# A change to a kernel

A Trainium2 kernel in raw Bass. Each change is traced through the code before it is run; then its result is given, and at the end why.

## The inputs

From the reference program:

~~~python
D_MODEL = 1024
BATCH = 1
SEQ = 256
DEPTH = 2
N_MIXERS = 2
N_CONV_LAYERS = (DEPTH + 1) // 2
N_LRU_LAYERS = DEPTH // 2
CONF_KERNEL = 31
D_RNN = D_MODEL
LRU_HEADS = 4
LRU_HEAD_DIM = D_RNN // LRU_HEADS
LRU_CONV = 4
LRU_C = 8.0
N_GROUPS = 4
EXPERTS_PER_GROUP = 8
N_EXPERTS = N_GROUPS * EXPERTS_PER_GROUP
TOP_K = 2
D_EXPERT = 512
ROW_BLOCK = 256
EPS = 1e-6
kernel_name = "hybrid_conformer_rglru_hmoe_adaln"
~~~

The reference program's inputs, by name, type and shape:

~~~text
x: float32 [1, 256, 1024]
c: float32 [1, 1024]
ada_w: float32 [2, 1024, 6144]
ada_b: float32 [2, 6144]
norm1_g: float32 [2, 1024]
norm2_g: float32 [2, 1024]
cm_w1: float32 [1, 1024, 2048]
cm_b1: float32 [1, 2048]
cm_dw: float32 [1, 31, 1024]
cm_dwb: float32 [1, 1024]
cm_ln_g: float32 [1, 1024]
cm_ln_b: float32 [1, 1024]
cm_w2: float32 [1, 1024, 1024]
cm_b2: float32 [1, 1024]
rg_wy: float32 [1, 1024, 1024]
rg_by: float32 [1, 1024]
rg_wx: float32 [1, 1024, 1024]
rg_bx: float32 [1, 1024]
rg_cw: float32 [1, 4, 1024]
rg_cb: float32 [1, 1024]
rg_wa: float32 [1, 4, 256, 256]
rg_ba: float32 [1, 4, 256]
rg_wi: float32 [1, 4, 256, 256]
rg_bi: float32 [1, 4, 256]
rg_lambda: float32 [1, 1024]
rg_wo: float32 [1, 1024, 1024]
rg_bo: float32 [1, 1024]
moe_wg: float32 [2, 1024, 4]
moe_bg: float32 [2, 4]
moe_wr: float32 [2, 1024, 32]
moe_br: float32 [2, 32]
moe_w_gate: float32 [2, 32, 1024, 512]
moe_w_up: float32 [2, 32, 1024, 512]
moe_w_down: float32 [2, 32, 512, 1024]
fin_ada_w: float32 [1024, 2048]
fin_ada_b: float32 [2048]
fin_g: float32 [1024]
~~~

## The kernel

This version passes the check below. Parts that the changes do not touch are left out, as marked.

~~~python
from contextlib import ExitStack
import concourse.bass as bass
from concourse import mybir
F32 = mybir.dt.float32
I32 = mybir.dt.int32
ALU = mybir.AluOpType
ACT = mybir.ActivationFunctionType
AX = mybir.AxisListType
P = 128
T = 256
TT = T // P
D = 1024
DC = D // P
EPS = 1e-6
TAPS = 31
LTAPS = 4
HEADS = 4
NG, NE = 4, 32
# ... lines 19 to 21 left out
SLOTS = 64
NSUB = P // SLOTS
MAXB = NE + (2 * T - NE) // SLOTS
MAXP = -(-MAXB // NSUB)
BIG = 1e30
GELU_A, GELU_B = 0.044715, 1.5957691216057308
PAR_A = {"n1": 0, "n2": 16, "fin": 32, "b1": 40, "dwb": 56, "lng": 64, "lnb": 72, "b2": 80, "c": 88}
PAR_B = {"by": 128, "bx": 136, "cb": 144, "ba": 152, "bi": 160, "lam": 168, "bo": 176, "cw": 184}
PAR_ADA = 256
# ... lines 31 to 33 left out
def dw_col(k, c):
    r = k * DC + c
    return PAR_DW + (r if r < DW_ROWS else P + r - DW_ROWS)
class Link:
    def __init__(self, eng, sem, base=0):
        self.eng, self.sem, self.base, self.n = eng, sem, base, 0
# ... lines 40 to 43 left out
def trunk(nc, x, c, ada_w, ada_b, norm1_g, norm2_g, cm_w1, cm_b1, cm_dw, cm_dwb, cm_ln_g, cm_ln_b,
# ... lines 45 to 48 left out
    with ctx:
        def sb(name, shape, dt=F32):
            return ctx.enter_context(nc.sbuf_tensor(name, shape, dt))
        def sem(name):
            return ctx.enter_context(nc.semaphore(name))
        ps = ctx.enter_context(nc.psum_tensor("ps", [P, 8, 512], F32))
        wbuf = sb("wbuf", [P, 24 * 1024])
        adabuf = sb("adabuf", [P, 2, 4, D])
        wab = sb("wab", [P, 2, HEADS, 2, 256])
        X = sb("X", [P, DC, T])
        H = sb("H", [P, DC, T])
        B = sb("B", [P, DC, T])
        C = sb("C", [P, DC, T])
# ... lines 62 to 68 stand in the diff
        brow = sb("brow", [1, 2, NG + NE])
        cb32 = sb("cb32", [P, DC, 32])
        rs = sb("rs", [P, T])
        gs = sb("gs", [P, DC])
        small = sb("small", [P, 8, DC])
        ident = sb("ident", [P, P])
        onesd = sb("onesd", [P, P])
        ones = sb("ones", [P, P])
        upper = sb("upper", [P, P])
        sel = sb("sel", [P, 1])
# ... lines 79 to 81 left out
        blk = sb("blk", [P, 2 * MAXP])
# ... lines 83 to 86 left out
        cnt = sb("cnt", [P, 4, NE])
        cmp3 = C[:, 0:5, :].rearrange("p c t -> p (c t)").rearrange("p (b e) -> p b e", e=NE)
# ... lines 89 to 96 stand in the diff
                              for i in range(3))
        scat = sg[:, 0, :]
        w1 = wbuf[:, 0:16384].rearrange("p (k n) -> p k n", k=DC)
        w2 = wbuf[:, 16384:24576].rearrange("p (k n) -> p k n", k=DC)
        rgw = [wbuf[:, i * 8192:(i + 1) * 8192].rearrange("p (k n) -> p k n", k=DC) for i in range(3)]
        vconf = V[:, :].rearrange("p (c t) -> p c t", c=DC)
# ... lines 103 to 110 left out
        xin = wbuf[:, 0:TT * D].rearrange("p (a d) -> p a d", a=TT)
# ... lines 112 to 114 left out
        s_x = sem("s_x")
# ... lines 116 to 118 left out
        s_wx, s_wy, s_wo, s_wab = sem("s_wx"), sem("s_wy"), sem("s_wo"), sem("s_wab")
# ... lines 120 to 124 left out
        dve_link = sem("dve_link")
        sel_ready = sem("sel_ready")
# ... lines 127 to 140 stand in the diff
        gb_ready = sem("gb_ready")
        mixer_read = sem("mixer_read")
        ux_mm, ux_ready, u_ready = sem("ux_mm"), sem("ux_ready"), sem("u_ready")
        q_mm, q_ready, g_in, g_sig, y_ready = sem("q_mm"), sem("q_ready"), sem("g_in"), sem("g_sig"), sem("y_ready")
        gate_mm, rg_ready, ta_ready, nk_in, nk_exp, nk_ln, nk_ready = (sem(n) for n in (
            "gate_mm", "rg_ready", "ta_ready", "nk_in", "nk_exp", "nk_ln", "nk_ready"))
        hs_ready = sem("hs_ready")
# ... lines 148 to 165 left out
        moe = [Moe(0), Moe(1)]
        def pcol(off, n=1):
            return par[:, off:off + n]
        def mcol(part, ch):
            return mod[:, part * DC + ch:part * DC + ch + 1]
# ... lines 171 to 174 left out
        def conv(g, link, ch, done):
            acc = B[:, ch, :]
            link(g.tensor_scalar(acc, vconf[:, ch, 0:T], pcol(dw_col(0, ch)), pcol(PAR_A["dwb"] + ch),
                                 ALU.mult, ALU.add))
            for k in range(1, TAPS):
                ins = g.scalar_tensor_tensor(out=acc, in0=vconf[:, ch, k:k + T], scalar=pcol(dw_col(k, ch)),
                                             in1=acc, op0=ALU.mult, op1=ALU.add)
                if k < TAPS - 1:
                    link(ins)
                else:
                    ins.then_inc(done, 1)
        block = ctx.enter_context(nc.Block())
        @block.sync
        def _(sp):
            def ada_load(part):
                src = ada_src(part).rearrange("(k p) n -> p k n", p=P)
                for h in range(2):
                    sp.wait_ge(ada_used, 2 * part + h + 1)
# ... lines 193 to 234 stand in the diff
                sp.dma_start(out[0, a * P:(a + 1) * P, :], htok[:, a, :]).then_inc(s_out, 16)
            sp.wait_ge(s_out, 16 * TT)
        @block.gpsimd
        def _(pool):
# ... lines 239 to 246 left out
            g.memset(onesd[:], 1.0 / D).then_inc(consts, 1)
            kw = dict(allow_small_or_imprecise_dtypes=True)
            g.iota(iota0[:], [[1, P]], base=0, channel_multiplier=0, **kw).then_inc(consts, 1)
            g.iota(iota1[:], [[1, P]], base=P, channel_multiplier=0, **kw).then_inc(consts, 1)
            g.iota(rev[:], [[-1, NE]], base=NE, channel_multiplier=0, **kw).then_inc(consts, 1)
# ... lines 252 to 257 stand in the diff
                link(g.tensor_tensor(sg[:, :, :], y, y, ALU.mult))
                link(g.tensor_scalar(sg[:, :, :], sg[:, :, :], GELU_A, 1.0, ALU.mult, ALU.add))
# ... lines 260 to 264 left out
        def _(act):
# ... lines 266 to 290 left out
                act.dma_start(wgr[:, l, :, NG:], moe_wr[l].rearrange("(k p) g -> p k g", p=P)).then_inc(s_router, 16)
            act.dma_start(brow[0:1, :, 0:NG], moe_bg.rearrange("(a l) g -> a l g", a=1)).then_inc(s_router, 16)
# ... lines 293 to 313 stand in the diff
                for n in range(DC):
                    act.wait_ge(o_mm, (k * DC + n) // 2 + 1)
                    if n == 0:
# ... lines 317 to 325 stand in the diff
            act.wait_ge(nk_exp, 2)
            a.activation(small[:, 5, :], small[:, 4, :], ACT.Ln).then_inc(nk_ln, 1)
            for m in range(DC):
                act.wait_ge(glu_mm, m + 1)
                if m >= 2:
# ... lines 331 to 349 stand in the diff
                act.wait_ge(ge_in, 2 * l + 2)
                a.activation(r1[:, 7, :], r1[:, 5, :], ACT.Exp).then_inc(ge_ready, 1)
            def tokens(l):
                act.wait_ge(ht_mm, 2 * l + 2)
                a.activation(htok[:, 1, :], ps[:, 2:4, :].rearrange("p b n -> p (b n)"), ACT.Copy).then_inc(ht_act, 1)
            def experts(l):
                m = moe[l]
                act.wait_ge(route_ready, l + 1)
                passes = act.value_load(tab[0:1, 0:1], min_val=1, max_val=MAXP)
                act.wait_ge(m.gath, 1)
                a.activation(xg[:, 0:4, :], ps[:, 6, :].rearrange("p (k s) -> p k s", k=4), ACT.Copy).then_inc(m.xga, 1)
                act.wait_ge(m.dnd, 1)
                act.sem_inc(m.dna, 1)
                with act.Fori(0, passes) as i:
                    act.wait_ge(m.used[1], i + 2)
                    act.wait_ge(m.hid, i + 1)
                    a.activation(sigb, ps[:, 4, :], ACT.Sigmoid).then_inc(m.sig, 1)
                    act.wait_ge(m.gath, i + 2)
                    a.activation(xg[:, 0:4, :], ps[:, 6, :].rearrange("p (k s) -> p k s", k=4), ACT.Copy).then_inc(m.xga, 1)
                    act.wait_ge(m.ht_mm, i + 1)
                    a.activation(hidT, ps[:, 4, :].rearrange("p (c s) -> p c s", c=FC), ACT.Copy).then_inc(m.ht, 1)
                    act.wait_ge(m.used[5], i + 2)
# ... lines 372 to 389 stand in the diff
            for h in range(HEADS):
                act.wait_ge(gate_mm, h + 1)
                act.wait_ge(u_ready, DC)
                for j in range(2):
                    n = 2 * h + j
                    a.activation(Dd[:, n, :], ps[:, 2 * (h % 2), j * T:(j + 1) * T], ACT.Sigmoid,
                                 bias=pcol(PAR_B["ba"] + n)).then_inc(rg_ready, 1)
                    a.activation(vflat[:, n, :], ps[:, 2 * (h % 2) + 1, j * T:(j + 1) * T], ACT.Sigmoid,
                                 bias=pcol(PAR_B["bi"] + n)).then_inc(rg_ready, 1)
            act.wait_ge(nk_ready, 1)
            act.wait_ge(rg_ready, 4 * HEADS)
            for n in range(DC):
                a.activation(H[:, n, :], Dd[:, n, :], ACT.Tanh, scale=small[:, 2, n:n + 1]).then_inc(ta_ready, 1)
                act.wait_ge(ta_ready, 2 * n + 1)
                a.activation(Dd[:, n, :], Dd[:, n, :], ACT.Exp, scale=small[:, 2, n:n + 1]).then_inc(ta_ready, 1)
# ... lines 405 to 419 stand in the diff
        def _(dve):
            v = nc.vector
            link = Link(dve, dve_link)
            def bc(t):
# ... lines 424 to 429 stand in the diff
                v.tensor_copy(par[:, i * P:i * P + PAR_TILES[i]],
                              ps[:, 4 + n % 4, 0:PAR_TILES[i]]).then_inc(par_ready, 1)
            dve.wait_ge(csig, 1)
# ... lines 433 to 472 stand in the diff
            v.tensor_tensor(small[:, 2, :], lam, small[:, 4, :], ALU.max).then_inc(nk_in, 1)
            link(v.tensor_scalar(small[:, 6, :], small[:, 4, :], 0.0, None, ALU.max))
            dve.wait_ge(nk_exp, 1)
            v.tensor_scalar(small[:, 4, :], small[:, 3, :], 1.0, None, ALU.add).then_inc(nk_exp, 1)
# ... lines 477 to 488 left out
            for m in range(DC):
# ... lines 490 to 514 stand in the diff
            def route(l):
# ... lines 516 to 562 left out
                link(v.tensor_tensor(cnt[:, 3, :], cnt[:, 2, :], cnt[:, 1, :], ALU.subtract))
                link(v.tensor_tensor(cmp3[:, :, :], cnt[:, 2, :].rearrange("p (o e) -> p o e", o=1).to_broadcast([P, 2 * MAXP, NE]),
# ... lines 565 to 572 stand in the diff
                for a in range(TT):
                    link(v.scalar_tensor_tensor(out=r32[:, 5, a, :], in0=cnt[:, 3, :], scalar=float(SLOTS),
# ... lines 575 to 578 left out
            def experts(l):
# ... lines 580 to 602 left out
                with dve.Fori(0, passes) as i:
# ... lines 604 to 617 left out
                    dve.wait_ge(m.used[3], i + 2)
# ... lines 619 to 622 left out
                    v.tensor_copy(scat[:, :], ps[:, 5, 0:T]).then_inc(m.sc, 1)
# ... lines 624 to 645 stand in the diff
                link(v.tensor_scalar(acc, vlru[:, n, 0:T], pcol(PAR_B["cw"] + n), pcol(PAR_B["cb"] + n),
                                     ALU.mult, ALU.add))
                for k in range(1, LTAPS):
                    ins = v.scalar_tensor_tensor(out=acc, in0=vlru[:, n, k:k + T], scalar=pcol(PAR_B["cw"] + k * DC + n),
# ... lines 650 to 664 left out
            for h in range(HEADS):
                two = slice(2 * h, 2 * h + 2)
                t = H[:, two, :]
                dve.wait_ge(b_ready, h + 1)
                link(v.tensor_tensor(t, t, vflat[:, two, :], ALU.mult))
                link(v.tensor_tensor(t, t, C[:, two, :], ALU.mult))
# ... lines 671 to 684 stand in the diff
        def _(pe):
            mm = nc.tensor.matmul
# ... lines 687 to 692 stand in the diff
                if q == 4:
# ... lines 694 to 711 stand in the diff
                        for j in range(4):
                            last = mm(ps[32 * j:32 * j + 32, 6 + n, :], cb32[:, 4 * h + j, :],
# ... lines 714 to 769 stand in the diff
                           start=(k == 0), stop=False, **kw)
                    last = mm(ps[:, 5, a * (NG + NE):(a + 1) * (NG + NE)], ones[0:1, :], brow[0:1, l, :],
                              start=False, stop=True, **kw)
                last.then_inc(lg_mm, 1)
                for a in range(TT):
                    for ch in range(DC):
# ... lines 776 to 781 stand in the diff
                mm(ps[:, 5, P + NE:P + 2 * NE], ones[:], mask[:, 0, :], start=True, stop=False, **kw)
                mm(ps[:, 5, P + NE:P + 2 * NE], upper[:], mask[:, 1, :], start=False, stop=True, **kw)
                mm(ps[:, 5, P + 2 * NE:P + 3 * NE], ones[:], mask[:, 0, :], start=True, stop=False, **kw)
                mm(ps[:, 5, P + 2 * NE:P + 3 * NE], ones[:], mask[:, 1, :], start=False, stop=True, **kw).then_inc(rank_mm, 1)
            def experts(l):
# ... lines 787 to 798 left out
                def scatter():
                    for ch in range(DC):
# ... lines 801 to 806 stand in the diff
                    mm(ps[:, b, :], scat[:, 0:P], htok[:, 0, 0:512], start=True, stop=False, **kw)
                pe.wait_ge(route_ready, l + 1)
                passes = pe.value_load(tab[0:1, 0:1], min_val=1, max_val=MAXP)
                with pe.Fori(0, passes) as i:
                    pe.wait_ge(m.xga, i + 1)
                    pe.wait_ge(m.xgd, i + 1)
                    pe.wait_ge(m.sc, i + 1)
# ... lines 814 to 820 stand in the diff
                                last = mm(ps[SLOTS * j:SLOTS * (j + 1), bank, :],
                                          xg[:, 4 * h + k, SLOTS * j:SLOTS * (j + 1)], wbuf[:, o:o + F],
                                          start=(h == 0 and k == 0), stop=(h == 1 and k == 3), **kw)
                        last.then_inc(m.used[ph], 1)
# ... lines 825 to 837 left out
                    pe.wait_ge(m.xga, i + 2)
# ... lines 839 to 845 stand in the diff
                                    o = ((4 + h) * NSUB + j) * 2048 + k * D + n * 512
# ... lines 847 to 849 left out
                        last.then_inc(m.used[4 + h], 1)
                pe.wait_ge(m.sc, passes + 1)
                pe.wait_ge(m.dna, passes + 1)
                pe.wait_ge(m.dnd, passes + 1)
                scatter().then_inc(m.y, 1)
            route(0)
            experts(0)
# ... lines 857 to 871 stand in the diff
                if h < 2:
# ... lines 873 to 875 left out
                for w in range(2):
                    for j in range(2):
                        for k in range(2):
# ... lines 879 to 905 stand in the diff
        "moe_w_up", "moe_w_down", "fin_ada_w", "fin_ada_b", "fin_g"]
def kernel(**inputs):
    import numpy as _np
# ... lines 909 to 915 stand in the diff
        arrays[f"in_{name}"] = a
# ... lines 917 to 921 left out
~~~

## The check

Each version is built for the chip and then run in the instruction-level simulator with its race detector on. The run must end, and the outputs must be finite and agree with the reference within bounds. A version can fail by a data race, a semaphore race, a deadlock, NaN or inf, wrong values, a read of memory that it has not written, or a refusal by the build. The simulator fills memory that was never written with NaN and refuses most reads of bytes that still belong to an earlier tile.

## Change 1, to the kernel above

~~~diff
--- before.py
+++ after.py
@@ -62,7 +62,9 @@
         Dd = sb("Dd", [P, DC, T])
         V = sb("V", [P, DC * (T + TAPS - 1)])
         sg = sb("sg", [P, 2, T])
-        rowsum = wab[:, 0, 0:2, :, :].rearrange("p h i j -> p (h i j)")
+        rowsum = sb("rowsum", [P, D])
+        modraw = sb("modraw", [P, 14 * DC])
+        diag = sb("diag", [P, NDIAG, P])
         par = sb("par", [P, 5 * P])
         mod = sb("mod", [P, 14 * DC])
         wgr = sb("wgr", [P, 2, DC, NG + NE])
@@ -89,8 +91,8 @@
         dflat = Dd[:, :, :].rearrange("p c t -> p (c t)")
         r32 = dflat[:, 0:6 * TT * NE].rearrange("p (i a e) -> p i a e", i=6, a=TT)
         dfree = 6 * TT * NE
-        tabf = sb("tabf", [P, 2 * MAXP + 1])
-        tab = sb("tab", [1, 2 * MAXP + 4], I32)
+        tabf = sb("tabf", [P, 4 * MAXP])
+        tab = sb("tab", [1, 4 * MAXP + 2], I32)
         gslot = sb("gslot", [P, 2, TT])
         gw = sb("gw", [P, 2, TT])
         pick, gate1, gate2 = (dflat[:, dfree + i * TT * P:dfree + (i + 1) * TT * P].rearrange("p (a s) -> p a s", a=TT)
@@ -127,14 +129,15 @@
         par_mm, par_ready = sem("par_mm"), sem("par_ready")
         x_mm, x_ready = sem("x_mm"), sem("x_ready")
         csig, cact = sem("csig"), sem("cact")
-        rows_ready, cols_mm, mod_ready = sem("rows_ready"), sem("cols_mm"), sem("mod_ready")
+        rows_ready, cols_mm, cols_ready, mod_ready = sem("rows_ready"), sem("cols_mm"), sem("cols_ready"), sem("mod_ready")
         sq_ready, ms_mm, xn_ready, h_ready = sem("sq_ready"), sem("ms_mm"), sem("xn_ready"), sem("h_ready")
         gs_ready = sem("gs_ready")
         inv_ready, root_ready, ln_inv, ln_root = sem("inv_ready"), sem("root_ready"), sem("ln_inv"), sem("ln_root")
         b2_ready, b_ready = sem("b2_ready"), sem("b_ready")
         glu_mm, sg_ready, v_ready = sem("glu_mm"), sem("sg_ready"), sem("v_ready")
         pad_ready = sem("pad_ready")
-        conv_dve = sem("conv_dve")
+        conv_dve, conv_mm, conv_pe = sem("conv_dve"), sem("conv_mm"), sem("conv_pe")
+        diag_ready, diag_used = sem("diag_ready"), sem("diag_used")
         mean_mm, cen_ready, csq_ready, var_mm, z_ready = sem("mean_mm"), sem("cen_ready"), sem("csq_ready"), sem("var_mm"), sem("z_ready")
         zs_ready, act_in = sem("zs_ready"), sem("act_in")
         o_mm, o_ready = sem("o_mm"), sem("o_ready")
@@ -193,42 +196,72 @@
                     sp.dma_start(adabuf[:, h, :, :], src[:, 4 * h:4 * h + 4, :]).then_inc(ada_landed[h], 16)
             def rows(w):
                 return w.rearrange("(k p) n -> p k n", p=P)
+            def experts_src(l):
+                return [w[l].rearrange("e (p k) f -> (e p) (k f)", p=P) for w in (moe_w_gate, moe_w_up, moe_w_down)]
+            def guess(l, matrix):
+                for h in range(2):
+                    for j in range(NSUB):
+                        slot = (2 * matrix + h) * NSUB + j
+                        sp.dma_start(wbuf[:, slot * 2048:(slot + 1) * 2048],
+                                     experts_src(l)[matrix][j * P:(j + 1) * P, h * 2048:(h + 1) * 2048]
+                                     ).then_inc(moe[l].landed[slot], 16)
             sp.dma_start(xin, x[0].rearrange("(a p) d -> p a d", p=P)).then_inc(s_x, 16)
-            for part in range(2):
-                ada_load(part)
-            sp.wait_ge(x_mm, 1)
+            ada_load(0)
+            ada_load(1)
+            sp.wait_ge(x_mm, DC // 2)
             sp.dma_start(w1, rows(cm_w1[0])).then_inc(s_w1, 16)
+            ada_load(2)
             sp.dma_start(w2, rows(cm_w2[0])).then_inc(s_w2, 16)
-            for part in range(2, 8):
-                ada_load(part)
+            ada_load(3)
+            ada_load(4)
+            sp.wait_ge(glu_mm, DC)
+            guess(0, 0)
+            guess(0, 1)
+            ada_load(5)
+            ada_load(6)
+            ada_load(7)
+            sp.wait_ge(o_mm, DC // 2)
+            guess(0, 2)
             def experts(l):
                 m = moe[l]
-                gsrc = moe_w_gate[l].rearrange("e (p k) f -> (e p) (k f)", p=P)
-                usrc = moe_w_up[l].rearrange("e (p k) f -> (e p) (k f)", p=P)
-                dsrc = moe_w_down[l].rearrange("e (p k) d -> (e p) (k d)", p=P)
                 sp.wait_ge(route_ready, l + 1)
                 passes = sp.value_load(tab[0:1, 0:1], min_val=1, max_val=MAXP)
-                nblk = sp.value_load(tab[0:1, 1:2], min_val=1, max_val=MAXB)
                 with sp.Fori(0, passes) as i:
                     ids = [sp.value_load(tab[0:1, bass.ds(i * NSUB + j + 2, 1)], min_val=0, max_val=NE - 1)
                            for j in range(NSUB)]
+                    load = [sp.value_load(tab[0:1, bass.ds(i * NSUB + j + 2 + 2 * MAXP, 1)], min_val=0, max_val=1)
+                            for j in range(NSUB)]
                     for ph in range(6):
-                        src, h = (gsrc, usrc, dsrc)[ph // 2], ph % 2
+                        src, h = experts_src(l)[ph // 2], ph % 2
                         sp.wait_ge(m.used[ph], i + 1)
                         for j in range(NSUB):
                             slot = ph * NSUB + j
                             dst = wbuf[:, slot * 2048:(slot + 1) * 2048]
+                            sp.wait_ge(m.landed[slot], (i + 1) * 16)
                             sp.dma_start(dst, src[bass.ds(ids[j] * P, P), h * 2048:(h + 1) * 2048],
-                                         cond=(i * NSUB + j < nblk)).then_inc(m.landed[slot], 16)
-            experts(0)
-            sp.wait_ge(moe[0].y, 1)
-            for w, s, i in ((rg_wx, s_wx, 0), (rg_wy, s_wy, 1), (rg_wo, s_wo, 2)):
+                                         cond=(load[j] > 0)).then_inc(m.landed[slot], 16)
+                return passes
+            passes = experts(0)
+            for i, (w, s) in enumerate(((rg_wx, s_wx), (rg_wy, s_wy), (rg_wo, s_wo))):
+                sp.wait_ge(moe[0].used[2 * i], passes + 1)
+                sp.wait_ge(moe[0].used[2 * i + 1], passes + 1)
                 sp.dma_start(rgw[i], rows(w[0])).then_inc(s, 16)
-                if i == 1:
+                if i == 0:
                     for n, g in enumerate((rg_wa, rg_wi)):
                         sp.dma_start(wab[:, n, :, :, :], g[0].rearrange("h (i p) j -> p h i j", p=P)).then_inc(s_wab, 16)
-            for part in range(8, 14):
-                ada_load(part)
+                if i == 1:
+                    ada_load(8)
+            ada_load(9)
+            sp.wait_ge(ux_mm, DC // 2)
+            guess(1, 0)
+            ada_load(10)
+            sp.wait_ge(q_mm, DC // 2)
+            guess(1, 1)
+            ada_load(11)
+            ada_load(12)
+            ada_load(13)
+            sp.wait_ge(o_mm, DC)
+            guess(1, 2)
             experts(1)
             for a in range(TT):
                 sp.wait_ge((ht_dve, ht_act)[a], 3)
@@ -252,6 +285,11 @@
             g.iota(blk[:], [[1, 2 * MAXP]], base=0, channel_multiplier=0, **kw).then_inc(consts, 1)
             g.iota(thr[:], [[SLOTS, T // SLOTS]], base=0, channel_multiplier=0, **kw).then_inc(consts, 1)
             g.memset(vconf[:, :, 0:TAPS - 1], 0.0).then_inc(pad_ready, 1)
+            pool.wait_ge(par_ready, 5)
+            for n, (ch, k) in enumerate((ch, k) for ch in PE_CHUNKS for k in range(TAPS)):
+                if n >= NDIAG:
+                    pool.wait_ge(diag_used, n - NDIAG + 1)
+                g.tensor_scalar(diag[:, n % NDIAG, :], ident[:], pcol(dw_col(k, ch)), None, ALU.mult).then_inc(diag_ready, 1)
             for q in range(DC // 2):
                 y = B[:, 2 * q:2 * q + 2, :]
                 pool.wait_ge(q_ready, 2 * q + 2)
@@ -293,21 +331,21 @@
             act.dma_start(brow[0:1, :, NG:], moe_br.rearrange("(a l) g -> a l g", a=1)).then_inc(s_router, 16)
             act.wait_ge(par_ready, 1)
             a.activation(small[:, 0, :], pcol(PAR_A["c"], DC), ACT.Sigmoid).then_inc(csig, 1)
-            def ada_rows(part):
+            def ada(part):
                 act.wait_ge(ada_used, 2 * part + 4)
-                if part >= 1:
-                    act.wait_ge(cols_mm, part)
                 a.activation(rowsum[:, :], ps[:, 6:8, :].rearrange("p b n -> p (b n)"), ACT.Copy).then_inc(rows_ready, 1)
-            def norm(k, src, sh_part):
-                act.wait_ge(x_ready, k + 1)
-                if k == 0:
-                    act.wait_ge(x_ready, 1)
-                a.activation(H[:, :, :], X[:, :, :], ACT.Square).then_inc(sq_ready, 1)
+                act.wait_ge(cols_mm, part + 1)
+                a.activation(modraw[:, part * DC:(part + 1) * DC], ps[:, 6, 0:DC], ACT.Copy).then_inc(cols_ready, 1)
+            def norm_stats(k):
+                for ch in range(DC):
+                    act.wait_ge(x_ready, k * DC + ch + 1)
+                    a.activation(H[:, ch, :], X[:, ch, :], ACT.Square).then_inc(sq_ready, 1)
                 act.wait_ge(inv_ready, k + 1)
                 a.activation(rs[:, :], rs[:, :], ACT.Sqrt).then_inc(root_ready, 1)
-                act.wait_ge(xn_ready, k + 1)
+            def norm_out(k, sh_part):
                 act.wait_ge(gs_ready, k + 1)
                 for ch in range(DC):
+                    act.wait_ge(xn_ready, (k * DC + ch) // 2 + 1)
                     a.activation(H[:, ch, :], H[:, ch, :], ACT.Identity, bias=mcol(sh_part, ch),
                                  scale=gs[:, ch:ch + 1]).then_inc(h_ready, 1)
             def out_proj(k, g1_part):
@@ -317,9 +355,10 @@
                         act.wait_ge(gb_ready, k + 1)
                     a.activation(C[:, n, :], ps[:, n // 2, (n % 2) * T:(n % 2 + 1) * T], ACT.Identity,
                                  bias=small[:, 1, n:n + 1], scale=mcol(g1_part, n)).then_inc(o_ready, 1)
-            for part in range(2):
-                ada_rows(part)
-            norm(0, X, 0)
+            norm_stats(0)
+            ada(0)
+            ada(1)
+            norm_out(0, 0)
             act.wait_ge(par_ready, 5)
             act.wait_ge(nk_in, 1)
             a.activation(small[:, 3, :], small[:, 2, :], ACT.Exp, scale=-1.0).then_inc(nk_exp, 1)
@@ -331,19 +370,27 @@
                     act.wait_ge(v_ready, m - 1)
                 a.activation(sg[:, m % 2, :], ps[:, m % 4, T:2 * T], ACT.Sigmoid,
                              bias=pcol(PAR_A["b1"] + DC + m)).then_inc(sg_ready, 1)
-                for part in ADA_AFTER.get(m, ()):
-                    ada_rows(part)
-            act.wait_ge(cen_ready, 1)
-            a.activation(Dd[:, :, :], C[:, :, :], ACT.Square).then_inc(csq_ready, 1)
+                if m == 2:
+                    ada(2)
+            for n, ch in enumerate(PE_CHUNKS):
+                act.wait_ge(conv_mm, n + 1)
+                a.activation(B[:, ch, :], ps[:, 5, 0:T], ACT.Identity, bias=pcol(PAR_A["dwb"] + ch)).then_inc(conv_pe, 1)
+            ada(3)
+            ada(4)
+            for q in range(DC // 2):
+                act.wait_ge(cen_ready, q + 1)
+                a.activation(Dd[:, 2 * q:2 * q + 2, :], C[:, 2 * q:2 * q + 2, :], ACT.Square).then_inc(csq_ready, 1)
             act.wait_ge(ln_inv, 1)
             a.activation(rs[:, :], rs[:, :], ACT.Sqrt).then_inc(ln_root, 1)
-            act.wait_ge(z_ready, 1)
             for ch in range(DC):
+                act.wait_ge(z_ready, ch // 2 + 1)
                 a.activation(Dd[:, ch, :], C[:, ch, :], ACT.Sigmoid, bias=pcol(PAR_A["lnb"] + ch),
                              scale=pcol(PAR_A["lng"] + ch)).then_inc(zs_ready, 1)
+            ada(5)
             act.wait_ge(act_in, DC)
             out_proj(0, 2)
-            norm(1, X, 3)
+            norm_stats(1)
+            norm_out(1, 3)
             def route(l):
                 act.wait_ge(ge_in, 2 * l + 1)
                 a.activation(r4[:, 1, :, :], r4[:, 0, :, :], ACT.Exp).then_inc(ge_ready, 1)
@@ -372,18 +419,24 @@
                     a.activation(dn[:, 0:512], ps[:, 6, :], ACT.Copy).then_inc(m.dna, 1)
             tokens(0)
             route(0)
+            ada(6)
+            ada(7)
             experts(0)
-            norm(2, X, 6)
-            act.wait_ge(par_ready, 5)
+            norm_stats(2)
+            norm_out(2, 6)
             act.wait_ge(pad_ready, 2)
             for n in range(DC):
                 act.wait_ge(ux_mm, n // 2 + 1)
                 a.activation(vlru[:, n, LTAPS - 1:], ps[:, n // 2, (n % 2) * T:(n % 2 + 1) * T], ACT.Identity,
                              bias=pcol(PAR_B["bx"] + n)).then_inc(ux_ready, 1)
+                if n % 4 == 3:
+                    ada(8 + n // 4)
             for n in range(DC):
                 act.wait_ge(q_mm, n // 2 + 1)
                 a.activation(B[:, n, :], ps[:, n // 2, (n % 2) * T:(n % 2 + 1) * T], ACT.Identity,
                              bias=pcol(PAR_B["by"] + n)).then_inc(q_ready, 1)
+                if n == 3:
+                    ada(10)
             for q in range(DC // 2):
                 act.wait_ge(g_in, q + 1)
                 a.activation(sg[:, :, :], sg[:, :, :], ACT.Sigmoid, scale=GELU_B).then_inc(g_sig, 1)
@@ -405,15 +458,17 @@
             for h in range(HEADS):
                 act.wait_ge(b2_ready, h + 1)
                 a.activation(H[:, 2 * h:2 * h + 2, :], H[:, 2 * h:2 * h + 2, :], ACT.Sqrt).then_inc(b_ready, 1)
-            for part in range(8, 14):
-                ada_rows(part)
+            for part in range(11, 14):
+                ada(part)
             act.wait_ge(hs_ready, DC)
             out_proj(1, 8)
-            norm(3, X, 9)
+            norm_stats(3)
+            norm_out(3, 9)
             tokens(1)
             route(1)
             experts(1)
-            norm(4, X, 12)
+            norm_stats(4)
+            norm_out(4, 12)
             act.wait_ge(fin_mm, 2)
             a.activation(htok[:, 1, :], ps[:, 2:4, :].rearrange("p b n -> p (b n)"), ACT.Copy).then_inc(ht_act, 1)
         @block.vector
@@ -424,6 +479,9 @@
                 return t.rearrange("p (o t) -> p o t", o=1).to_broadcast([P, DC, T])
             dve.wait_ge(consts, 8)
             v.tensor_reduce(sel[:, :], ident[:, 0:P:32], AX.X, ALU.add).then_inc(sel_ready, 1)
+            for ch in range(DC):
+                dve.wait_ge(x_mm, ch // 2 + 1)
+                v.tensor_copy(X[:, ch, :], ps[:, ch // 2, (ch % 2) * T:(ch % 2 + 1) * T]).then_inc(x_ready, 1)
             order = (0, 2, 1, 3, 4)
             for n, i in enumerate(order):
                 dve.wait_ge(par_mm, n + 1)
@@ -433,40 +491,41 @@
             dve.wait_ge(par_ready, 1)
             link(v.tensor_tensor(small[:, 1, :], small[:, 0, :], pcol(PAR_A["c"], DC), ALU.mult))
             v.tensor_copy(cb32[:, :, :], small[:, 1, :].rearrange("p (c o) -> p c o", o=1).to_broadcast([P, DC, 32])).then_inc(cact, 1)
-            dve.wait_ge(x_mm, 1)
-            link(v.tensor_copy(X[:, 0:4, :].rearrange("p c t -> p (c t)"), ps[:, 0:2, :].rearrange("p b n -> p (b n)")))
-            v.tensor_copy(X[:, 4:8, :].rearrange("p c t -> p (c t)"), ps[:, 2:4, :].rearrange("p b n -> p (b n)")).then_inc(x_ready, 1)
-            def ada_cols(part):
-                dve.wait_ge(cols_mm, part + 1)
-                v.tensor_tensor(mod[:, part * DC:(part + 1) * DC], ps[:, 5, 0:DC],
-                                pcol(PAR_ADA + part * DC, DC), ALU.add).then_inc(mod_ready, 1)
-            def norm(k, gain, sc_part):
-                dve.wait_ge(mod_ready, sc_part + 1)
+            mods = [0]
+            def ada_bias(first, last):
+                dve.wait_ge(cols_ready, last + 1)
+                both = slice(first * DC, (last + 1) * DC)
+                v.tensor_tensor(mod[:, both], modraw[:, both], par[:, PAR_ADA + first * DC:PAR_ADA + (last + 1) * DC],
+                                ALU.add).then_inc(mod_ready, 1)
+                mods[0] += 1
+                dve.wait_ge(mod_ready, mods[0])
+            def norm_stats(k):
+                dve.wait_ge(ms_mm, k + 1)
+                link(v.tensor_scalar(rs[:, :], ps[:, 4, 0:T], EPS, None, ALU.add))
+                v.reciprocal(rs[:, :], rs[:, :]).then_inc(inv_ready, 1)
+            def norm_gain(k, gain, sc_part):
                 if k >= 1:
                     dve.wait_ge(h_ready, k * DC)
                 v.scalar_tensor_tensor(out=gs[:, :], in0=mod[:, sc_part * DC:(sc_part + 1) * DC], scalar=1.0,
                                        in1=pcol(gain, DC), op0=ALU.add, op1=ALU.mult).then_inc(gs_ready, 1)
-                dve.wait_ge(ms_mm, k + 1)
-                link(v.tensor_scalar(rs[:, :], ps[:, 4, 0:T], EPS, None, ALU.add))
-                v.reciprocal(rs[:, :], rs[:, :]).then_inc(inv_ready, 1)
+            def pairs(t):
+                return t.rearrange("p (o t) -> p o t", o=1).to_broadcast([P, 2, T])
+            def norm_out(k):
                 dve.wait_ge(root_ready, k + 1)
-                v.tensor_tensor(H[:, :, :], X[:, :, :], bc(rs[:, :]), ALU.mult).then_inc(xn_ready, 1)
+                dve.wait_ge(x_ready, (k + 1) * DC)
+                for q in range(DC // 2):
+                    two = slice(2 * q, 2 * q + 2)
+                    v.tensor_tensor(H[:, two, :], X[:, two, :], pairs(rs[:, :]), ALU.mult).then_inc(xn_ready, 1)
             def out_proj(k, bias, g1_part):
-                dve.wait_ge(mod_ready, g1_part + 1)
                 v.tensor_tensor(small[:, 1, :], mod[:, g1_part * DC:(g1_part + 1) * DC], pcol(bias, DC),
                                 ALU.mult).then_inc(gb_ready, 1)
                 for n in range(DC):
                     dve.wait_ge(o_ready, k * DC + n + 1)
-                    ins = v.tensor_tensor(X[:, n, :], X[:, n, :], C[:, n, :], ALU.add)
-                    if n < DC - 1:
-                        link(ins)
-                    else:
-                        ins.then_inc(x_ready, 1)
-                dve.wait_ge(x_ready, 2 * k + 2)
-            for part in range(2):
-                ada_cols(part)
-            dve.wait_ge(x_ready, 1)
-            norm(0, PAR_A["n1"], 1)
+                    v.tensor_tensor(X[:, n, :], X[:, n, :], C[:, n, :], ALU.add).then_inc(x_ready, 1)
+            norm_stats(0)
+            ada_bias(0, 1)
+            norm_gain(0, PAR_A["n1"], 1)
+            norm_out(0)
             dve.wait_ge(par_ready, 5)
             lam = pcol(PAR_B["lam"], DC)
             link(v.tensor_scalar(small[:, 4, :], lam, -1.0, None, ALU.mult))
@@ -490,25 +549,36 @@
                 dve.wait_ge(sg_ready, m + 1)
                 v.scalar_tensor_tensor(out=vconf[:, m, TAPS - 1:], in0=ps[:, m % 4, 0:T], scalar=pcol(PAR_A["b1"] + m),
                                        in1=sg[:, m % 2, :], op0=ALU.add, op1=ALU.mult).then_inc(v_ready, 1)
+                if m == DC - 2:
+                    continue
+                if m == DC - 1:
+                    dve.wait_ge(v_ready, m)
+                    conv(v, link, m - 1, conv_dve)
+                    continue
                 dve.wait_ge(v_ready, m + 1)
                 conv(v, link, m, conv_dve)
-                for part in ADA_AFTER.get(m, ()):
-                    ada_cols(part)
             dve.wait_ge(mean_mm, 1)
-            v.tensor_tensor(C[:, :, :], B[:, :, :], bc(ps[:, 4, 0:T]), ALU.subtract).then_inc(cen_ready, 1)
+            for q in range(DC // 2):
+                two = slice(2 * q, 2 * q + 2)
+                v.tensor_tensor(C[:, two, :], B[:, two, :], pairs(ps[:, 4, 0:T]), ALU.subtract).then_inc(cen_ready, 1)
             dve.wait_ge(var_mm, 1)
             link(v.tensor_scalar(rs[:, :], ps[:, 4, T:2 * T], EPS, None, ALU.add))
             v.reciprocal(rs[:, :], rs[:, :]).then_inc(ln_inv, 1)
             dve.wait_ge(ln_root, 1)
-            v.tensor_tensor(C[:, :, :], C[:, :, :], bc(rs[:, :]), ALU.mult).then_inc(z_ready, 1)
-            dve.wait_ge(z_ready, 1)
+            for q in range(DC // 2):
+                two = slice(2 * q, 2 * q + 2)
+                v.tensor_tensor(C[:, two, :], C[:, two, :], pairs(rs[:, :]), ALU.mult).then_inc(z_ready, 1)
             for ch in range(DC):
+                dve.wait_ge(z_ready, ch // 2 + 1)
                 link(v.tensor_scalar(H[:, ch, :], C[:, ch, :], pcol(PAR_A["lng"] + ch), pcol(PAR_A["lnb"] + ch),
                                      ALU.mult, ALU.add))
                 dve.wait_ge(zs_ready, ch + 1)
                 v.tensor_tensor(B[:, ch, :], H[:, ch, :], Dd[:, ch, :], ALU.mult).then_inc(act_in, 1)
+            ada_bias(2, 4)
             out_proj(0, PAR_A["b2"], 2)
-            norm(1, PAR_A["n2"], 4)
+            norm_stats(1)
+            norm_gain(1, PAR_A["n2"], 4)
+            norm_out(1)
             def tokens(l):
                 dve.wait_ge(ht_mm, 2 * l + 1)
                 v.tensor_copy(htok[:, 0, :], ps[:, 0:2, :].rearrange("p b n -> p (b n)")).then_inc(ht_dve, 1)
@@ -565,8 +635,11 @@
                                      blk[:, :].rearrange("p (b o) -> p b o", o=1).to_broadcast([P, 2 * MAXP, NE]), ALU.is_le))
                 link(v.tensor_reduce(tabf[:, 0:2 * MAXP], cmp3[:, :, :], AX.X, ALU.add))
                 link(v.tensor_scalar(tabf[:, 0:2 * MAXP], tabf[:, 0:2 * MAXP], float(NE - 1), None, ALU.min))
-                link(v.tensor_copy(tab[0:1, 2:2 + 2 * MAXP], tabf[0:1, 0:2 * MAXP]))
-                link(v.tensor_copy(tab[0:1, 1:2], cnt[0:1, 2, NE - 1:NE]))
+                load = tabf[:, 2 * MAXP:4 * MAXP]
+                link(v.tensor_scalar(load, blk[:, :], cnt[:, 2, NE - 1:NE], None, ALU.is_lt))
+                link(v.tensor_tensor(cnt[:, 0, 0:NSUB], tabf[:, 0:NSUB], blk[:, 0:NSUB], ALU.not_equal))
+                link(v.tensor_tensor(load[:, 0:NSUB], load[:, 0:NSUB], cnt[:, 0, 0:NSUB], ALU.mult))
+                link(v.tensor_copy(tab[0:1, 2:2 + 4 * MAXP], tabf[0:1, 0:4 * MAXP]))
                 link(v.tensor_scalar(tabf[:, 0:MAXP], blk[:, 0:2 * MAXP:2], cnt[:, 2, NE - 1:NE], None, ALU.is_lt))
                 link(v.tensor_reduce(tabf[:, MAXP:MAXP + 1], tabf[:, 0:MAXP], AX.X, ALU.add))
                 v.tensor_copy(tab[0:1, 0:1], tabf[0:1, MAXP:MAXP + 1]).then_inc(route_ready, 1)
@@ -624,22 +697,20 @@
                     dve.wait_ge(m.used[5], i + 2)
                     v.tensor_copy(dn[:, 512:1024], ps[:, 7, :]).then_inc(m.dnd, 1)
                     assert lk.n == EXPERT_LINKS, lk.n
+                ada_bias(*((5, 7), (11, 13))[l])
                 g2 = 6 * l + 5
-                dve.wait_ge(mod_ready, g2 + 1)
                 dve.wait_ge(m.y, 1)
                 for ch in range(DC):
-                    ins = v.scalar_tensor_tensor(out=X[:, ch, :], in0=ps[:, ch // 2, (ch % 2) * T:(ch % 2 + 1) * T],
-                                                 scalar=mcol(g2, ch), in1=X[:, ch, :], op0=ALU.mult, op1=ALU.add)
-                    if ch < DC - 1:
-                        link(ins)
-                    else:
-                        ins.then_inc(x_ready, 1)
-                dve.wait_ge(x_ready, 2 * l + 3)
+                    v.scalar_tensor_tensor(out=X[:, ch, :], in0=ps[:, ch // 2, (ch % 2) * T:(ch % 2 + 1) * T],
+                                           scalar=mcol(g2, ch), in1=X[:, ch, :], op0=ALU.mult,
+                                           op1=ALU.add).then_inc(x_ready, 1)
             tokens(0)
             route(0)
             experts(0)
             dve.memset(vlru[:, :, 0:LTAPS - 1], 0.0).then_inc(pad_ready, 1)
-            norm(2, PAR_A["n1"] + DC, 7)
+            norm_gain(2, PAR_A["n1"] + DC, 7)
+            norm_stats(2)
+            norm_out(2)
             for n in range(DC):
                 dve.wait_ge(ux_ready, n + 1)
                 acc = C[:, n, :]
@@ -671,14 +742,17 @@
                 for n in (2 * h, 2 * h + 1):
                     link(v.tensor_tensor_scan(vflat[:, n, :], Dd[:, n, :], H[:, n, :], 0.0, ALU.mult, ALU.add))
                     v.tensor_tensor(B[:, n, :], B[:, n, :], vflat[:, n, :], ALU.mult).then_inc(hs_ready, 1)
-            for part in range(8, 14):
-                ada_cols(part)
+            ada_bias(8, 10)
             out_proj(1, PAR_B["bo"], 8)
-            norm(3, PAR_A["n2"] + DC, 10)
+            norm_gain(3, PAR_A["n2"] + DC, 10)
+            norm_stats(3)
+            norm_out(3)
             tokens(1)
             route(1)
             experts(1)
-            norm(4, PAR_A["fin"], 13)
+            norm_gain(4, PAR_A["fin"], 13)
+            norm_stats(4)
+            norm_out(4)
             dve.wait_ge(fin_mm, 1)
             v.tensor_copy(htok[:, 0, :], ps[:, 0:2, :].rearrange("p b n -> p (b n)")).then_inc(ht_dve, 1)
         @block.tensor
@@ -687,6 +761,13 @@
             kw = dict(skip_group_check=True)
             pe.wait_ge(consts, 8)
             pe.sem_inc(ada_used, 2)
+            pe.wait_ge(s_x, 16)
+            for ch in range(DC):
+                for a in range(TT):
+                    last = mm(ps[:, ch // 2, (ch % 2) * T + a * P:(ch % 2) * T + (a + 1) * P],
+                              xin[:, a, ch * P:(ch + 1) * P], ident[:], start=True, stop=True, **kw)
+                if ch % 2:
+                    last.then_inc(x_mm, 1)
             for q, i in enumerate((0, 2, 1, 3, 4)):
                 n = PAR_TILES[i]
                 pe.wait_ge(s_par[i], 16 * PAR_DMAS[i])
@@ -694,18 +775,12 @@
                     pe.wait_ge(par_ready, 1)
                 mm(ps[:, 4 + q % 4, 0:n], ptile[i][0:n, :], ident[0:n, 0:n],
                    start=True, stop=True).then_inc(par_mm, 1)
-            pe.wait_ge(s_x, 16)
-            for ch in range(DC):
-                for a in range(TT):
-                    last = mm(ps[:, ch // 2, (ch % 2) * T + a * P:(ch % 2) * T + (a + 1) * P],
-                              xin[:, a, ch * P:(ch + 1) * P], ident[:], start=True, stop=True)
-            last.then_inc(x_mm, 1)
             def ada(part):
                 if part == 0:
                     pe.wait_ge(cact, 1)
                     pe.wait_ge(par_ready, 5)
                 else:
-                    pe.wait_ge(rows_ready, part)
+                    pe.wait_ge(cols_ready, part)
                 for h in range(2):
                     pe.wait_ge(ada_landed[h], 16 * (part + 1))
                     for n in range(2):
@@ -714,56 +789,71 @@
                                       adabuf[:, h, j, n * 512:(n + 1) * 512], start=(h == 0), stop=(h == 1), **kw)
                     last.then_inc(ada_used, 1)
                 pe.wait_ge(rows_ready, part + 1)
-                if part >= 1:
-                    pe.wait_ge(mod_ready, part)
                 if part == 0:
-                    pe.wait_ge(x_ready, 1)
                     pe.wait_ge(sel_ready, 1)
                 for ch in range(DC):
-                    last = mm(ps[:, 5, ch:ch + 1], rowsum[:, ch * P:(ch + 1) * P], sel[:, :], start=True, stop=True, **kw)
+                    last = mm(ps[:, 6, ch:ch + 1], rowsum[:, ch * P:(ch + 1) * P], sel[:, :], start=True, stop=True, **kw)
                 last.then_inc(cols_mm, 1)
             def norm(k):
-                pe.wait_ge(sq_ready, k + 1)
                 for ch in range(DC):
+                    pe.wait_ge(sq_ready, k * DC + ch + 1)
                     last = mm(ps[:, 4, 0:T], onesd[:], H[:, ch, :], start=(ch == 0), stop=(ch == DC - 1), **kw)
                 last.then_inc(ms_mm, 1)
-                pe.wait_ge(h_ready, DC * (k + 1))
-            def proj(bank, off, w, col, src):
+            def proj(bank, off, w, col, src, ready=None, base=0):
                 for k in range(DC):
+                    if ready is not None:
+                        pe.wait_ge(ready, base + k + 1)
                     last = mm(ps[:, bank, off:off + T], w[:, k, col:col + P], src[:, k, :],
                               start=(k == 0), stop=(k == DC - 1), **kw)
                 return last
+            pe.wait_ge(par_ready, 1)
+            pe.wait_ge(par_ready, 5)
+            norm(0)
             ada(0)
             ada(1)
-            norm(0)
             pe.wait_ge(s_w1, 16)
             pe.wait_ge(par_ready, 5)
             for m in range(DC):
                 if m >= 4:
                     pe.wait_ge(v_ready, m - 3)
-                proj(m % 4, 0, w1, m * P, H)
+                proj(m % 4, 0, w1, m * P, H, h_ready if m == 0 else None)
                 proj(m % 4, T, w1, D + m * P, H).then_inc(glu_mm, 1)
-                for part in ADA_AFTER.get(m, ()):
-                    ada(part)
-            pe.wait_ge(conv_dve, DC)
+                if m == 2:
+                    ada(2)
+            for n, ch in enumerate(PE_CHUNKS):
+                pe.wait_ge(v_ready, ch + 1)
+                if n:
+                    pe.wait_ge(conv_pe, n)
+                for k in range(TAPS):
+                    pe.wait_ge(diag_ready, n * TAPS + k + 1)
+                    last = mm(ps[:, 5, 0:T], diag[:, (n * TAPS + k) % NDIAG, :], vconf[:, ch, k:k + T],
+                              start=(k == 0), stop=(k == TAPS - 1), **kw)
+                    if k < TAPS - 1:
+                        last.then_inc(diag_used, 1)
+                last.then_inc(conv_mm, 1)
+            ada(3)
+            ada(4)
             for ch in range(DC):
+                pe.wait_ge(conv_dve, min(ch + 1, DC - len(PE_CHUNKS)))
+                if ch >= DC - len(PE_CHUNKS):
+                    pe.wait_ge(conv_pe, ch + 1 - DC + len(PE_CHUNKS))
                 last = mm(ps[:, 4, 0:T], onesd[:], B[:, ch, :], start=(ch == 0), stop=(ch == DC - 1), **kw)
             last.then_inc(mean_mm, 1)
-            pe.wait_ge(csq_ready, 1)
             for ch in range(DC):
+                pe.wait_ge(csq_ready, ch // 2 + 1)
                 last = mm(ps[:, 4, T:2 * T], onesd[:], Dd[:, ch, :], start=(ch == 0), stop=(ch == DC - 1), **kw)
             last.then_inc(var_mm, 1)
+            ada(5)
             pe.wait_ge(s_w2, 16)
-            pe.wait_ge(act_in, DC)
             for n in range(DC):
-                last = proj(n // 2, (n % 2) * T, w2, n * P, B)
+                last = proj(n // 2, (n % 2) * T, w2, n * P, B, act_in if n == 0 else None)
                 if n % 2:
                     last.then_inc(o_mm, 1)
             norm(1)
             def route(l):
                 pe.wait_ge(s_router, 16 * 6)
                 pe.wait_ge(o_ready, DC * (l + 1))
-                pe.wait_ge(mod_ready, 8 + 6 * l)
+                pe.wait_ge(h_ready, DC * (2 * l + 2))
                 for a in range(TT):
                     for k in range(DC):
                         mm(ps[:, 5, a * (NG + NE):(a + 1) * (NG + NE)], H[:, k, a * P:(a + 1) * P], wgr[:, l, k, :],
@@ -776,6 +866,9 @@
                         last = mm(ps[:, 2 * a + ch // 4, (ch % 4) * P:(ch % 4 + 1) * P], H[:, ch, a * P:(a + 1) * P],
                                   ident[:], start=True, stop=True, **kw)
                     last.then_inc(ht_mm, 1)
+                if l == 0:
+                    ada(6)
+                    ada(7)
                 pe.wait_ge(mask_ready, l + 1)
                 mask = r32[:, 4, :, :]
                 mm(ps[:, 5, P:P + NE], upper[:], mask[:, 0, :], start=True, stop=True, **kw)
@@ -801,6 +894,7 @@
                         last = mm(ps[:, ch // 2, (ch % 2) * T:(ch % 2 + 1) * T], dn[:, ch * P:(ch + 1) * P],
                                   scat[:, :], start=False, stop=False, **kw)
                     return last
+                pe.wait_ge(cols_ready, (8, 14)[l])
                 gather(1)
                 pe.wait_ge(m.sc, 1)
                 for b in range(4):
@@ -814,7 +908,7 @@
                     for ph in range(4):
                         bank, h = 4 + ph // 2, ph % 2
                         for j in range(NSUB):
-                            pe.wait_ge(m.landed[ph * NSUB + j], (i + 1) * 16)
+                            pe.wait_ge(m.landed[ph * NSUB + j], (i + 2) * 16)
                         for k in range(4):
                             for j in range(NSUB):
                                 o = (ph * NSUB + j) * 2048 + k * F
@@ -839,7 +933,7 @@
                     pe.wait_ge(m.xgd, i + 2)
                     for h in range(2):
                         for j in range(NSUB):
-                            pe.wait_ge(m.landed[(4 + h) * NSUB + j], (i + 1) * 16)
+                            pe.wait_ge(m.landed[(4 + h) * NSUB + j], (i + 2) * 16)
                         for k in range(2):
                             for n in range(2):
                                 for j in range(NSUB):
@@ -857,15 +951,19 @@
             norm(2)
             pe.wait_ge(s_wx, 16)
             for n in range(DC):
-                last = proj(n // 2, (n % 2) * T, rgw[0], n * P, H)
+                last = proj(n // 2, (n % 2) * T, rgw[0], n * P, H, h_ready if n == 0 else None, 2 * DC)
                 if n % 2:
                     last.then_inc(ux_mm, 1)
+                if n % 4 == 3:
+                    ada(8 + n // 4)
             pe.wait_ge(s_wy, 16)
             for n in range(DC):
                 pe.wait_ge(ux_ready, 2 * (n // 2) + 2)
                 last = proj(n // 2, (n % 2) * T, rgw[1], n * P, H)
                 if n % 2:
                     last.then_inc(q_mm, 1)
+                if n == 3:
+                    ada(10)
             pe.wait_ge(s_wab, 32)
             for h in range(HEADS):
                 pe.wait_ge(u_ready, 2 * h + 2)
@@ -879,27 +977,29 @@
                             last = mm(ps[:, 2 * (h % 2) + w, j * T:(j + 1) * T], wab[:, w, h, k, j * P:(j + 1) * P],
                                       C[:, 2 * h + k, :], start=(k == 0), stop=(k == 1), **kw)
                 last.then_inc(gate_mm, 1)
-            for part in range(8, 14):
+            for part in range(11, 14):
                 ada(part)
             pe.wait_ge(s_wo, 16)
-            pe.wait_ge(hs_ready, DC)
             pe.wait_ge(rg_ready, 4 * HEADS)
             for n in range(DC):
-                last = proj(n // 2, (n % 2) * T, rgw[2], n * P, B)
+                last = proj(n // 2, (n % 2) * T, rgw[2], n * P, B, hs_ready if n == 0 else None)
                 if n % 2:
                     last.then_inc(o_mm, 1)
             norm(3)
             route(1)
             experts(1)
             norm(4)
+            pe.wait_ge(h_ready, 5 * DC)
             for a in range(TT):
                 for ch in range(DC):
                     last = mm(ps[:, 2 * a + ch // 4, (ch % 4) * P:(ch % 4 + 1) * P], H[:, ch, a * P:(a + 1) * P],
                               ident[:], start=True, stop=True, **kw)
                 last.then_inc(fin_mm, 1)
-ADA_AFTER = {3: (2,), 5: (3,), 7: (4, 5, 6, 7)}
 PAR_DMAS = (9, 8, 2, 1, 1)
 EXPERT_LINKS = 9
+PE_CHUNKS = (7,)
+NDIAG = 4
+DMA_SCRATCH = 1024
 _INS = ["x", "c", "ada_w", "ada_b", "norm1_g", "norm2_g", "cm_w1", "cm_b1", "cm_dw", "cm_dwb", "cm_ln_g",
         "cm_ln_b", "cm_w2", "cm_b2", "rg_wy", "rg_by", "rg_wx", "rg_bx", "rg_cw", "rg_cb", "rg_wa", "rg_ba",
         "rg_wi", "rg_bi", "rg_lambda", "rg_wo", "rg_bo", "moe_wg", "moe_bg", "moe_wr", "moe_br", "moe_w_gate",
@@ -909,7 +1009,7 @@
     import concourse.bacc as _bacc
     from concourse import mybir as _mybir
     from concourse.bass_utils import run_bass_kernel_spmd as _run
-    nc = _bacc.Bacc("TRN2", target_bir_lowering=False, num_devices=1)
+    nc = _bacc.Bacc("TRN2", target_bir_lowering=False, num_devices=1, dynamic_dma_scratch_size=DMA_SCRATCH)
     arrays, args = {}, []
     for name in _INS:
         a = _np.ascontiguousarray(inputs[name])
~~~

### Trace

1. Hunks, in order.
 - Buffers: `rowsum` leaves `wab` for its own tile; `modraw`, `diag` (4 slots) are new; `tabf` and `tab` grow.
 - Semaphores: `cols_ready`, `conv_mm`, `conv_pe`, `diag_ready`, `diag_used` are new.
 - Sync: guessed expert weights are loaded early into `wbuf`; `landed` starts from the guess; ada loads are spread out.
 - Pool: builds 31 diagonal matrices.
 - ScalarE: ada copies rows out of banks 6 and 7 and columns out of bank 6; norms go per chunk; chunk 7 of the conv leaves bank 5; the layer-norm squares go in pairs.
 - VectorE: X copies come first; bias adds take several parts; `cen_ready`, `z_ready`, `xn_ready`, `x_ready` become finer.
 - TensorE: x transposes come first; ada columns go to bank 6; conv of chunk 7 on bank 5; mean, variance and projections wait per chunk.
 - Build: `dynamic_dma_scratch_size=1024`.

2. Space. Growth per partition is 4096 + 448 + 2048, plus 39·4 for `tabf` and 38·4 for `tab` (MAXB 39, MAXP 20), about 6.9 KB. The Trainium skill gives 224 KiB active less a 16 KiB descriptor carveout. The old kernel fitted in the remainder, and the carveout falls by 15 KiB if the option counts bytes per partition, which covers the growth.

3. Start-up. Does any engine wait in a circle? TensorE does the x transposes, with `x_mm` once per pair, hence once per bank 0 to 3. VectorE copies two chunks from each bank after that bank's increment. Then five parameter transposes run on banks 4, 5, 6, 7, 4. TensorE waits `par_ready` 5 before `norm(0)` uses bank 4. ScalarE squares chunk by chunk, TensorE raises `ms_mm`, VectorE raises `inv_ready`, and ScalarE roots and only then enters `ada(0)`; TensorE has the same order. No circle. Where `ptile` lives is left out, and this is not resolved by printed lines; the `x_mm` wait ahead of `w1` now covers only the x transposes, but `w1` also stands behind `ada_load(1)`, which waits for `ada(0)` and so for the parameter ones.

4. Ada chain. `ada_used` starts at 2 and `ada(p)` brings it to 2p + 4. ScalarE copies rows, TensorE waits `rows_ready` p + 1, writes columns into bank 6, ScalarE waits `cols_mm` p + 1 and copies to `modraw`, and the next part waits `cols_ready`. Banks 6 and 7 are handed over strictly. Before the experts' gather stands `pe.wait_ge(cols_ready, (8, 14)[l])`, closing reuse of 6 and 7. `ada_load(7)` needs 16, reached in `ada(6)` inside `route(0)`; part 6 has been loaded before it, so the Sync queue moves on.

5. Guesses. `guess(0, 0)` and `guess(0, 1)` fill slots 0 to 7, columns 0 to 16383, which is `w1`; the wait is `glu_mm` 8, its last reader. `guess(0, 2)` fills 16384 to 24575, `w2`, after `o_mm` 4. Layer 1 uses `ux_mm` 4, `q_mm` 4 and `o_mm` 8 for the three `rgw` parts. Each slot then has 16 before trip 0; Sync waits (i + 1)·16 before the next load and TensorE waits (i + 2)·16, so trip 0 needs 32. One load in flight per semaphore, which holds.

6. Conv of chunk 7. Pool writes diagonals 0 to 30, waiting `diag_used` n − 3; the last, n = 30, waits 27. TensorE increments after k = 0 to 29, giving 30. VectorE skips conv at m = 6, and at m = 7 runs `conv(v, link, m - 1, conv_dve)`, so `conv_dve` ends at 7, as `min(ch + 1, 7)` requires. Chunk 7 waits `conv_pe` 1. Bank 5 is written by TensorE and read by ScalarE after `conv_mm`. Sound.

7. Layer norm. Mean goes to `ps[:, 4, 0:T]`, variance to `ps[:, 4, T:2 * T]`: 256 fp32 each, so both halves of one 2 KiB bank, on all four quadrants. Formerly one VectorE instruction read the whole mean, then one `csq_ready` let the variance begin. Now VectorE runs four instructions, each reading `pairs(ps[:, 4, 0:T])`:
 - q = 0 raises `cen_ready` to 1.
 - ScalarE waits `cen_ready, q + 1`, squares pair 0 and raises `csq_ready` to 1.
 - TensorE for ch = 0 waits `csq_ready, ch // 2 + 1`, which is 1, and writes bank 4.
 Does anything keep VectorE's reads for q = 1, 2, 3 ahead of that write? TensorE's own earlier waits concern `conv_dve`, `conv_pe` and, before those, ada; none counts `cen_ready`. VectorE waits for nothing between its four instructions. So the write for ch = 0 and 1 is unordered against three reads of the same bank, ch = 2 and 3 against two, and ch = 4 and 5 against one. Only ch = 6 and 7 come after all reads.

8. Is the overlap real in time? Each subtraction covers 512 elements per partition from PSUM, about (120 + 512)/0.96 = 660 ns by the skill's table. The square of pair 0 takes some (224 + 512)/1.2 = 610 ns. Pair 0 is therefore squared near 1.3 µs, while VectorE reads for q = 2 until about 2.0 µs. The matmul writes while VectorE reads. Disjoint columns do not help: the Trainium skill's PSUM page says a TensorE write and a VectorE read of one bank and quadrant collide even at different columns, and that the hardware does not arbitrate.

9. Remaining places. In the second half, `pairs(rs[:, :])` reads SBUF, and `ln_inv` follows `var_mm`, so that read of bank 4 is ordered. Sigmoid overwrites `Dd` only after `ln_root`, which follows `var_mm`. Pair-wise norm output reads SBUF `X` and `rs`; the bank 4 read comes after `ms_mm`. The recurrent projections keep `ux_ready, 2 * (n // 2) + 2`, a whole-bank wait. The new `load` table multiplies out blocks whose guess was right in pass 0; its columns start at 2 + 2·MAXP, matching the read.

10. Weighing. The open place is the unseen `ptile`, which nothing printed turns into a fault. The layer-norm bank is a fault in the printed lines: splitting the subtraction removed the ordering that one large `cen_ready` gave, and usual timing makes the accesses overlap. The forecast is a PSUM bank conflict on bank 4 between VectorE's mean reads and TensorE's variance writes, met in the first layer before any result could be compared.

Verdict before the run: it fails with a data race (chance of passing: 10 in 100).

### Result

The version failed with a data race.

~~~text
PsumBankConflict: PSUM bank conflict (core 0): PE WRITE(ps) and the earlier DVE READ(ps) both use PSUM bank 4, partitions 0-31, and nothing orders them: the earlier instruction is DVE instruction #266 and engine PE is only synchronized with DVE instructions through #263.
Prior Instruction I-1662 : DVE TensorTensor out=[dt.float32@C_set+1536:[[2048, 128], [1, 512]]] in=[dt.float32@B_set+1536:[[2048, 128], [1, 512]], dt.float32@ps_set+2048:[[4096, 128], [0, 2], [1, 256]]] op=AluOpType.subtract  update:S[cen_ready]++1
Current Instruction I-2765 :  PE Matmult wait:S[csq_ready]>=1 out=[dt.float32@ps_set+2304:[[4096, 128], [1, 256]]] in=[dt.float32@Dd_set:[[2048, 128], [1, 256]], dt.float32@onesd_set:[[128, 128], [1, 128]]] start_tensor_calc=True stop_tensor_calc=False tile_size=(128, 128) tile_position=(0, 0) 
~~~

## Trying a fix

Step 7 found it. DVE instruction #266 is the q = 3 subtraction; PE's first variance matmul writes ps bank 4 after `csq_ready` 1, hence synchronized only through #263, the q = 0 one. TensorE must count all four `cen_ready` increments before that matmul.

~~~diff
--- before.py
+++ after.py
@@ -840,4 +840,5 @@
                 last = mm(ps[:, 4, 0:T], onesd[:], B[:, ch, :], start=(ch == 0), stop=(ch == DC - 1), **kw)
             last.then_inc(mean_mm, 1)
+            pe.wait_ge(cen_ready, DC // 2)
             for ch in range(DC):
                 pe.wait_ge(csq_ready, ch // 2 + 1)
~~~

Four `cen_ready` increments complete only after all reads of the mean, so every variance matmul follows them. VectorE needs only `mean_mm` to reach them, so no circle forms; the pairwise squares stay, and no space is added. The other split reads of PSUM printed here are ordered. The remaining risk is a later fault that the early stop hid: the expert guesses, the new load table, or the unseen home of `ptile`. Chance of passing: 80 in 100.

The patched version passed the check.

The check passed, so the run confirms that the conflict is gone and no later fault shows in the simulator; the patched version was not run on a chip. The patch cures the fault, since even the first variance write needs every mean read of its bank finished. It gives up the overlap of variance matmuls with later subtractions; the pairwise squares stay. A wait in ScalarE before its first square would also serve, but would hold the squares back.

## Why change 1 failed

The rule comes from the Trainium skill's PSUM page: two engines may not touch one bank and quadrant at once, even at different columns.

Before the change, one subtraction read the whole mean before the single `cen_ready`, so `csq_ready` covered every read.

A chip would be harmed when the two overlap: by that page it raises `PSUM_COLLISION`, and colliding readers mostly get wrong data. That overlap was not run on a chip.

The trace in hindsight. The forecast before the run was right, and step 7 decided it by counting the reads still open at each variance matmul. Step 8's estimate, 658 + 613 ns for pair 0 against about 1975 ns for the end of q = 2, recounts correctly, but was not timed.

Step 2 rested on a guess about the unit of the scratch option, and step 3 left `ptile` open on left-out lines. The patched version keeps both, so the build accepts the space and the simulator found no `ptile` race; neither settles a chip. No second fault was named.

To carry over. When one instruction that reads a PSUM bank is split into several, each with its own increment, check that the next access by another engine to that bank in the same quadrants, whatever its columns, is ordered after the last piece and not only after the first.
